# A change to a kernel

A Trainium2 kernel in raw Bass for eight cores. Each change is traced through the code before it is run; then its result is given, and at the end why.

## The inputs

From the reference program:

~~~python
D_MODEL = 2048
BATCH = 4
SEQ = 2048
DEPTH = 1
PLE_DIM = 256
EPS = 1e-6
NEG = -1e30
POOL_WIDTH = D_MODEL // 2
POOL_WINDOWS = (2, 4, 8, 16)
POOL_GROUPS = len(POOL_WINDOWS)
POOL_GROUP_DIM = POOL_WIDTH // POOL_GROUPS
HEAD_DIM = 128
N_HEADS = (D_MODEL // 2) // HEAD_DIM
N_KV_GROUPS = 2
HEADS_PER_GROUP = N_HEADS // N_KV_GROUPS
NSA_WIDTH = N_HEADS * HEAD_DIM
KV_WIDTH = N_KV_GROUPS * HEAD_DIM
N_BRANCH = 3
IN_WIDTH = POOL_WIDTH + NSA_WIDTH + 6 * KV_WIDTH + N_HEADS * N_BRANCH
ATTN_SCALE = HEAD_DIM ** -0.5
CMP_BLOCK = 32
CMP_STRIDE = 16
CMP_HIDDEN = 128
SEL_BLOCK = 64
N_SELECT = 16
SEL_QCHUNK = 32
WINDOW = 512
WIN_QBLOCK = 128
ROPE_THETA = 500000.0
ROPE_DIM = HEAD_DIM // 4
D_FF = -(-8 * D_MODEL // (3 * 256)) * 256
kernel_name = "hymba_pool_nsa_swiglu_ple"
def setup_inputs(seed: int = 0) -> dict:
    key = jax.random.key(seed)
    ks = jax.random.split(key, 24)
    f32 = jnp.float32
    L = DEPTH
    def nrm(k, shape, scale):
        return jax.random.normal(k, shape, f32) * scale
    def gain(k, shape):
        return 1.0 + 0.02 * jax.random.normal(k, shape, f32)
    return {
        'x': jax.random.normal(ks[0], (BATCH, SEQ, D_MODEL), f32),
        'p': jax.random.normal(ks[1], (DEPTH, BATCH, SEQ, PLE_DIM), f32),
        'in_norm_g': gain(ks[2], (L, D_MODEL)),
        'w_in': nrm(ks[3], (L, D_MODEL, IN_WIDTH), D_MODEL ** -0.5),
        'pool_w': nrm(ks[4], (L, POOL_GROUPS, POOL_GROUP_DIM, POOL_GROUP_DIM), POOL_GROUP_DIM ** -0.5),
        'pool_scale': gain(ks[5], (L, POOL_WIDTH)),
        'cmp_k_pe': nrm(ks[6], (L, CMP_BLOCK, HEAD_DIM), 0.02),
        'cmp_k_w1': nrm(ks[7], (L, CMP_BLOCK * HEAD_DIM, CMP_HIDDEN), (CMP_BLOCK * HEAD_DIM) ** -0.5),
        'cmp_k_w2': nrm(ks[8], (L, CMP_HIDDEN, HEAD_DIM), CMP_HIDDEN ** -0.5),
        'cmp_v_pe': nrm(ks[9], (L, CMP_BLOCK, HEAD_DIM), 0.02),
        'cmp_v_w1': nrm(ks[10], (L, CMP_BLOCK * HEAD_DIM, CMP_HIDDEN), (CMP_BLOCK * HEAD_DIM) ** -0.5),
        'cmp_v_w2': nrm(ks[11], (L, CMP_HIDDEN, HEAD_DIM), CMP_HIDDEN ** -0.5),
        'w_out': nrm(ks[12], (L, D_MODEL, D_MODEL), D_MODEL ** -0.5),
        'ffn_norm_g': gain(ks[13], (L, D_MODEL)),
        'w_gate': nrm(ks[14], (L, D_MODEL, D_FF), D_MODEL ** -0.5),
        'w_up': nrm(ks[15], (L, D_MODEL, D_FF), D_MODEL ** -0.5),
        'w_down': nrm(ks[16], (L, D_FF, D_MODEL), D_FF ** -0.5),
        'ple_norm_g': gain(ks[17], (L, D_MODEL)),
        'w_ple_gate': nrm(ks[18], (L, D_MODEL, D_MODEL), D_MODEL ** -0.5),
        'w_ple_proj': nrm(ks[19], (L, PLE_DIM, D_MODEL), PLE_DIM ** -0.5),
        'final_norm_g': gain(ks[20], (D_MODEL,)),
    }
~~~

## The kernel

This version passes the check below. Parts that the changes do not touch are left out, as marked.

~~~python
import numpy as np
from contextlib import ExitStack
import concourse.bass as bass
import concourse.mybir as mybir
from concourse.bass_utils import run_bass_kernel_spmd
F32 = mybir.dt.float32
BF16 = mybir.dt.bfloat16
AF = mybir.ActivationFunctionType
ALU = mybir.AluOpType
BIG = 1.0e30
SCALE = 128.0 ** -0.5
ARENA_BYTES = 212000
X_ORDER = [0, 1, 4, 6, 12, 2, 3, 5, 7, 13, 14, 15, 8, 9, 10, 11]
NQ_FF = [(0, 12), (12, 22), (22, 34), (34, 44)]
class Signal:
    def __init__(self, sem, counts, counted):
        self.sem = sem
        self.counts = counts
        self.counted = counted
        self.n = 0
    def up(self, point):
        self.n += 1
        self.counts[point] = self.n
        return self.sem, 1
    def landed(self, point):
        self.n += 16
        self.counts[point] = self.n
        return self.sem, 16
    def at(self, point):
        return self.sem, self.counts[point] if self.counted else 1
class Arena:
    def __init__(self, nc, nbytes):
        self.nbytes = nbytes
        self.t = nc.alloc_sbuf_tensor("arena", [128, nbytes // 4], F32)
# ... lines 35 to 51 left out
    def __init__(self, arena, start, end, name=""):
        self.a = arena
        self.p = start
        self.end = end
        self.name = name
    def take(self, shape, dtype=F32, parts=128):
        n = int(np.prod(shape)) * (2 if dtype == BF16 else 4)
        n = (n + 31) // 32 * 32
        off = self.p
        self.p += n
        assert self.p <= self.end, ("carver overflow", self.name, self.p, self.end)
        return self.a.view(off, shape, dtype, parts)
def plan_projection():
    plan = []
# ... lines 66 to 68 left out
    begun, moved = [], []
    def bank(group, b=None):
        if b is None:
            b = turn[0] % 5
            turn[0] += 1
        before = tenant.get(b)
        tenant[b] = group
        return b, before
    def outer(kind, lts, banks, dcs):
        plan.append(("mm", kind, tuple(lts), tuple(banks), tuple(dcs)))
    def ev_a(kind, lt, b):
        sl = None
        if kind != 1:
            sl = stages[0] % 2
            stages[0] += 1
        plan.append(("eva", kind, lt, b, sl, stages[0] - 1))
        return sl, stages[0] - 1
    def ev_b(kind, lt, sl, nth):
        if kind != 1:
            plan.append(("evb", kind, lt, sl, nth))
    def step(new=None):
        done = None
        if begun:
            kind, lt, b = begun.pop(0)
            done = (kind, lt) + ev_a(kind, lt, b)
        if moved:
            ev_b(*moved.pop(0))
        if done is not None:
            moved.append(done)
        if new is not None:
            begun.append(new)
    def proj(kind, lt, extra=()):
        b, before = bank((kind, lt))
        outer(kind, (lt,), ((b, before),), range(16))
        step((kind, lt, b))
        plan.extend(extra)
    t4 = (0, 1, 2, 3)
    b0 = [bank((0, lt), lt) for lt in t4]
    b1 = [bank((1, lt), 4 + lt) for lt in range(3)]
    for j in range(8):
        plan.append(("prep", 0, j))
        outer(0, t4, b0, (2 * j, 2 * j + 1))
        if j >= 4:
            outer(1, t4[0:3], b1, (2 * j - 8, 2 * j - 7))
        if j == 3:
            plan.append(("consts", 0))
    plan.append(("stat1", 0))
    outer(1, t4[0:3], b1, range(8, 16))
    e = [(0, lt) + ev_a(0, lt, lt) for lt in (0, 1)]
    for lt in range(3):
        ev_a(1, lt, 4 + lt)
    ev_b(*e[0])
    ev_b(*e[1])
    plan.append(("prep", 1, 0))
    e += [(0, lt) + ev_a(0, lt, lt) for lt in (2, 3)]
    outer(1, (3,), (bank((1, 3), 0),), range(16))
    ev_a(1, 3, 0)
    prepared = {(1, 0)}
    turn[0] = 1
    def prep(ch, j):
        if ch < 4 and (ch, j) not in prepared:
            prepared.add((ch, j))
            return [("prep", ch, j)]
        return []
    for ch in (1, 2, 3):
        lts = [4 * ch + i for i in range(4)]
        banks = [bank((0, lt)) for lt in lts]
        for j in range(8):
            plan.extend(prep(ch, j))
            if ch == 1 and j < 2:
                ev_b(*e[2 + j])
            outer(0, lts, banks, (2 * j, 2 * j + 1))
            if j == 0:
                step()
        if ch == 1:
            plan.append(("consts", 1))
        b = bank((1, lts[0]))
        outer(1, lts[0:1], (b,), range(0, 6))
        plan.append(("stat1", ch))
        begun.extend((0, lt, bb[0]) for lt, bb in zip(lts, banks))
        step()
        outer(1, lts[0:1], (b,), range(6, 16))
        step((1, lts[0], b[0]))
        plan.extend(prep(ch + 1, 0))
        spread = {2: ([("diag", 0)], [("bcast", 0), ("diag", 1)], [("bcast", 1)]),
                  3: ([("diag", 2)], [("bcast", 2), ("diag", 3)], [("bcast", 3)])}.get(ch, ([], [], []))
        proj(1, lts[1], spread[0])
        plan.extend(prep(ch + 1, 1))
        proj(1, lts[2], prep(ch + 1, 2) + spread[1])
        step()
        proj(1, lts[3], prep(ch + 1, 3) + spread[2])
# ... lines 160 to 163 left out
    for lt in range(16):
# ... lines 165 to 168 left out
        b, before = bank((5, i))
# ... lines 170 to 177 left out
FRATE = 80.0 / 150.0
AHEAD = 3
def plan_attention():
# ... lines 181 to 187 left out
        at = {}
# ... lines 189 to 204 left out
    for gi in range(4):
        for q in range(4):
            for cc in range(2):
                n = (gi * 4 + q) * 2 + cc
                fill += [("u0", n), ("u1", n)]
                if cc == 1 and waiting:
                    fill.append(("yp", waiting.pop(0)))
            waiting.append(gi * 4 + q)
    fill.append(("yp", waiting.pop(0)))
    plan = []
# ... lines 215 to 231 left out
    def on7(what):
        plan.append(what + (held7[0],))
        held7[0] = what
# ... lines 235 to 275 left out
    plan = []
    later = []
    count = {"n": 0, "sq": 0, "mid": 0, "norm": 0, "gu": 0, "dn": 0, "ss": 0, "gs": 0, "out": 0}
    def take(key):
        count[key] += 1
        return count[key] - 1
    def square(first):
        if first is None:
            return None
        return (take("sq"), "last" if first == "last" else "first" if first else take("mid"))
    def nsum(pc):
        return lambda: plan.append(("ns", take("norm"), pc))
    def nscale(pc, gi, out=False):
        def f():
            k = count["norm"] - 1
            base = None
            if out:
                base = count["out"]
                count["out"] += 16
            plan.append(("nb", k, pc))
            later.extend(("nx", k, pc, gi, m, base) for m in range(16))
        return f
    def flush():
        plan.extend(later)
        del later[:]
    def blocks(todo, hooks, rate=2):
        for i, f in enumerate(todo):
            f()
            plan.extend(later[:rate])
            del later[:rate]
            for h in hooks.get(i, ()):
                h()
    def o_block(q, mm, t):
        def f():
            m = X_ORDER[q * 4 + mm]
            plan.append(("o", take("n"), q, mm, m, t, square("last" if q == 3 and mm == 3 else q == 0 and mm == 0)))
        return f
# ... lines 313 to 318 left out
    def g_block(g, half, ci, t):
        def f():
            n = take("n")
            take("n")
            gu_last[g] = n
            plan.append(("g", n, g, half, ci, t, take("ss")))
        return f
    def load_gu(g):
        plan.append(("ldg", g, gu_last.get(g - 2)))
    def load_dn(fq, mq):
        k = take("dn")
        plan.append(("ldd", k, fq, mq, dn_last.get(k - 2)))
        return k
    def d_block(k, fq, mq, mm, t, sq):
        def f():
            n = take("n")
            dn_last[k] = n
            c0, c1 = NQ_FF[fq]
            plan.append(("d", n, k, mm, mq * 4 + mm, t, c1 - c0, square(sq(mq * 4 + mm))))
        return f
    for fq, (c0, c1) in enumerate(NQ_FF):
# ... lines 340 to 370 left out
    def f_block(q, mm, pc):
        def f():
            n = take("n")
            take("n")
            m = q * 4 + mm
            plan.append(("f", n, q, mm, m, pc, take("gs"), square("last" if m == 15 else m == 0)))
        return f
# ... lines 378 to 395 left out
NPG = 6
GRP = [(0, 3), (3, NPG), (NPG, 9), (9, 12), (12, 16)]
PIECES = {0: (0, 0, 512), 1: (1, 0, 512), 2: (1, 0, 256), 3: (1, 256, 512)}
NOT_ = 14
def emit(counts, counted):
    nc = bass.Bass("TRN2", target_bir_lowering=False)
    def din(name, shape):
        return nc.dram_tensor(name, list(shape), F32, kind="ExternalInput").ap()
# ... lines 404 to 433 left out
    out_d = nc.dram_tensor("out", [16, 128, 1024], F32, kind="ExternalOutput").ap()
    st = ExitStack()
    A = Arena(nc, ARENA_BYTES)
    ps = [st.enter_context(nc.psum_tensor(f"ps{i}", [128, 512], F32)) for i in range(8)]
    psb = [p[:].bitcast(BF16) for p in ps]
    def signal(name):
        return Signal(st.enter_context(nc.semaphore(name)), counts.setdefault(name, {}), counted)
    def flat(ap):
        return ap.rearrange("p a b -> p (a b)")
    CONST_END = 26624
    CC = Carver(A, 0, CONST_END, "const")
    tri = CC.take([3, 128], BF16)
    ident = tri[:, 0, :]
# ... lines 447 to 457 left out
    GF_OFF = CC.p
# ... lines 459 to 470 left out
    kcmpT = CC.take([2, 128], BF16)
    vcmp1 = CC.take([2, 164], BF16)
    PC = Carver(A, CONST_END, ARENA_BYTES, "persist")
    Q_OFF = PC.p
    qT = PC.take([2, 8, 4, 128], BF16)
    K_OFF = PC.p
    kall = PC.take([8, 2048], BF16)
    v1 = PC.take([4, 16, 132], BF16)
    YMIX_OFF = PC.p
# ... lines 480 to 484 left out
    SLOT = {"A": T0 + 65536, "B": YMIX_OFF + 16384, "C": Q_OFF}
    END0 = T0 + 65536 + 16384
    xs = [A.view(YMIX_OFF + 4096 * i, [2, 512]) for i in range(4)]
    TK = Carver(A, K_OFF, K_OFF + 16384, "prep")
    sqb = [TK.take([2, 512]) for _ in range(2)]
    acc2 = TK.take([2, 512])
    accF = TK.take([512])
    diag0 = TK.take([4, 128])
    EC = Carver(A, END0, ARENA_BYTES, "end")
    stage = [EC.take([4, 128], BF16) for _ in range(2)]
    rtmp = [EC.take([4, 32]) for _ in range(2)]
    rtmp2 = [EC.take([4, 32]) for _ in range(2)]
    GFC = Carver(A, GF_OFF, GF_OFF + 8192, "gfc")
    rstdB = GFC.take([8, 144])
    hid = GFC.take([3, 256])
    SMC = Carver(A, CC.p, CONST_END, "small")
# ... lines 501 to 505 left out
    kph = kall[:, 4:8].rearrange("p r (l n) -> p r l n", l=16)
# ... lines 507 to 510 left out
    AC = Carver(A, K_OFF + 16384, K_OFF + 32768, "attn")
# ... lines 512 to 516 left out
    PT = [A.view(END0 + 1024 * i, [4, 128], BF16) for i in range(4)]
    HID_OFF = GF_OFF + 4608
# ... lines 519 to 526 left out
    D_END = CONST_END + 65536
# ... lines 528 to 535 left out
    TMP = Carver(A, 768, 12288, "tmp")
    sq = [TMP.take([512]) for _ in range(2)]
    acc = [TMP.take([512]) for _ in range(2)]
    diagr = TMP.take([4, 128])
    sqL = flat(diagr)
    GF = Carver(A, GF_OFF, GF_OFF + 8192, "gf")
# ... lines 542 to 547 left out
    og = A.view(T0, [16, 256], F32)
# ... lines 549 to 563 left out
    l_dn = [signal(f"l_dn{i}") for i in range(2)]
    l_dx = signal("l_dx")
    l_pg = [l_wo[q] for q in range(4)]
    l_pp = [l_wU[q] for q in range(4)]
    d_out = [l_h[k] for k in range(14)]
    d_og = [l_h[14], l_h[15], l_cos, l_sin, l_selb]
    pe_grp, pe_tr, pe_st, pe_bc, pe_cb, pe_hid, pe_co = (signal("pe_" + n) for n in "grp tr st bc cb hid co".split())
    pe_s, pe_c1, pe_pv, pe_yt, pe_neg, pe_u, pe_yp = (signal("pe_" + n) for n in "s c1 pv yt neg u yp".split())
    pe_blk, pe_ns, pe_nb = (signal("pe_" + n) for n in "blk ns nb".split())
    a_sq, a_xg, a_ev, a_rt, a_bc, a_cb, a_hid, a_z, a_gate = (signal("a_" + n) for n in "sq xg ev rt bc cb hid z gate".split())
    a_exp, a_yp, a_sq2, a_ns, a_sg, a_gain, a_bcS = (signal("a_" + n) for n in "exp yp sq2 ns sg gain bcS".split())
    v_xg, v_acc, v_st, v_rsc, v_dg, v_rt, v_rope, v_ev, v_co = (signal("v_" + n) for n in "xg acc st rsc dg rt rope ev co".split())
    v_rs, v_o1, v_o2, v_c1, v_top, v_sel, v_neg, v_yt, v_u, v_fin = (signal("v_" + n) for n in "rs o1 o2 c1 top sel neg yt u fin".split())
    v_add, v_mul, v_nr, v_nd, v_nx, v_fm, v_og = (signal("v_" + n) for n in "add mul nr nd nx fm og".split())
    p_one, p_v1, p_cmp, p_y, p_gelu, p_neg, p_u, p_acc, p_og = (signal("p_" + n) for n in "one v1 cmp y gelu neg u acc og".split())
    P1 = plan_projection()
    P2, end_yt, nbank = plan_attention()
    P3 = plan_rest(end_yt)
    def sync(s):
        def load_x(n):
            s.dma_start(out=flat(xs[n % 4]), in_=xin_d[n]).then_inc(*l_xs[n % 4].landed(n))
        s.dma_start(out=flat(gcol), in_=gcol_d).then_inc(*l_gcol.landed(0))
        for n in range(4):
            load_x(n)
        for step in P1:
            if step[0] == "prep":
                n = step[1] * 8 + step[2]
                if n + 4 < 32:
# ... lines 592 to 603 left out
        def load_h(m):
            s.dma_start(out=flat(hres[m]), in_=xT_d[m]).then_inc(*l_h[m].landed("h"))
        score_of = {}
        value_of = {}
        for step in P2:
# ... lines 609 to 628 left out
        for step in P3:
# ... lines 630 to 641 left out
            elif step[0] == "tail":
                for gi, (m0, m1) in enumerate(GRP):
                    if m0 < NPG:
                        s.wait_ge(*p_og.at(m1 - 1))
                    else:
                        s.wait_ge(*v_og.at(m1 - 1))
                    s.dma_start(out=out_d[m0:m1, :, 768:1024].rearrange("m p t -> p m t"), in_=og[:, m0:m1]).then_inc(*d_og[gi].landed(("og", gi)))
        for n in range(18, 32):
            s.wait_ge(*d_out[n % NOT_].at(("o", n)))
        for gi in range(5):
            s.wait_ge(*d_og[gi].at(("og", gi)))
        s.nop()
    def gpsimd(p):
        p.memset(ones_f, 1.0).then_inc(*p_one.up(0))
        p.memset(nstt[:, 7, :], 1e-6).then_inc(*p_one.up(1))
        def load_w(slot, key):
            w, src = {"A": wA, "B": wB, "C": wC}[slot], wB_d[key]
            for u in range(4):
                p.dma_start(out=flat(w[:, 4 * u:4 * u + 4, :]), in_=src[:, 2048 * u:2048 * (u + 1)]).then_inc(*l_w[slot, u].landed(key))
        load_w("A", 0)
        p.dma_start(out=flat(tri), in_=c_tri_d).then_inc(*l_tri.landed(0))
        load_w("B", 1)
        p.memset(v1[:, :, :, 128:132], 1.0).then_inc(*p_v1.up(0))
        load_w("C", 2)
        for kv, (w1d, w2d, ped) in enumerate([(w1k_d, w2k_d, pek_d), (w1v_d, w2v_d, pev_d)]):
            p.dma_start(out=peT[kv], in_=ped).then_inc(*l_pe[kv].landed(0))
            if kv == 0:
                p.wait_ge(*a_xg.at(31))
                p.wait_ge(*v_xg.at(31))
            p.dma_start(out=flat(w1[kv]), in_=w1d).then_inc(*l_w1[kv].landed(0))
            p.dma_start(out=w2[kv], in_=w2d).then_inc(*l_w2[kv].landed(0))
        p.memset(vcmp1, 0.0).then_inc(*p_cmp.up("v"))
        p.memset(kcmpT, 0.0).then_inc(*p_cmp.up("k"))
        for g in range(2):
            p.wait_ge(*p_cmp.at("v"))
            p.dma_start(out=vcmp1[:, g, 129:161], in_=c_overlap_d).then_inc(*l_ovl[g].landed(0))
            p.wait_ge(*l_ovl[g].at(0))
            p.memset(vcmp1[0:127, g, 128:129], 1.0).then_inc(*p_cmp.up(("one", g)))
        p.wait_ge(*pe_grp.at((0, 15)))
        load_w("A", 3)
        p.wait_ge(*pe_grp.at((1, 15)))
        load_w("B", 4)
        p.dma_start(out=cvalid, in_=c_cvalid_d).then_inc(*l_cval.landed(0))
        p.dma_start(out=flat(Emat), in_=c_E_d).then_inc(*l_E.landed(0))
        for step in P1:
            if step[0] == "hid" and step[2] == 1:
                kv = step[1]
                p.wait_ge(*a_hid.at((kv, 1)))
                p.tensor_tensor(out=y_, in0=y_, in1=x_, op=ALU.mult).then_inc(*p_y.up((kv, 0)))
                p.wait_ge(*p_y.at((kv, 0)))
                p.tensor_tensor(out=y_, in0=y_, in1=x_, op=ALU.add).then_inc(*p_y.up((kv, 1)))
            elif step[0] == "gelu":
                kv = step[1]
                p.wait_ge(*a_z.at(kv))
                for g in range(2):
                    p.tensor_tensor(out=geluT[:, 2 * kv + g, 0:127], in0=z_[:, 127 * g:127 * g + 127], in1=x_[:, 127 * g:127 * g + 127], op=ALU.mult).then_inc(*p_gelu.up((kv, g)))
        p.wait_ge(*p_gelu.at((1, 1)))
        p.dma_start(out=flat(wgates), in_=wG_d).then_inc(*l_wg.landed(0))
        p.wait_ge(*pe_hid.at(1))
        p.dma_start(out=poolw.rearrange("p a b c -> p (a b c)"), in_=poolw_d).then_inc(*l_pw.landed(0))
        p.memset(negT.rearrange("p a b c -> p (a b c)"), 0.0).then_inc(*p_neg.up(0))
        def load_u(c):
            p.dma_start(out=flat(Uc[c % 4]), in_=wU_d[c]).then_inc(*l_wU[c % 4].landed(c))
# ... lines 705 to 707 left out
        for step in P2:
            if step[0] == "u1":
# ... lines 710 to 714 left out
                while sh < 2 << gi:
# ... lines 716 to 719 left out
                    else:
                        p.wait_ge(*p_u.at((n, k - 1)))
                    dst = sbuf2[k % 2]
                    p.tensor_tensor(out=dst[:, :, sh:144], in0=cur[:, :, sh:144], in1=cur[:, :, 0:144 - sh], op=ALU.add).then_inc(*p_u.up((n, k)))
                    cur = dst
                    sh *= 2
# ... lines 726 to 734 left out
        def load_gu(g):
            i = (g % 2) * 2
            p.dma_start(out=flat(wgu[i]), in_=wg_d[g]).then_inc(*l_gu[i].landed(g))
            p.dma_start(out=flat(wgu[i + 1]), in_=wu_d[g]).then_inc(*l_gu[i + 1].landed(g))
# ... lines 739 to 743 left out
        for step in P3:
            if step[0] in ("o", "d", "f"):
                how = step[-1]
                if how is not None and how[1] not in ("first", "last"):
# ... lines 748 to 752 left out
                    if added is not None:
                        p.wait_ge(*p_acc.at(added))
                    added = k
                    p.tensor_tensor(out=a_, in0=a_, in1=sq[k % 2][:, 0:c1 - c0], op=ALU.add).then_inc(*p_acc.up(k))
            elif step[0] == "ldg":
                g, blk = step[1:]
# ... lines 759 to 776 left out
            elif step[0] == "tail":
                p.wait_ge(*a_bcS.at(0))
                for m in range(NPG):
                    p.tensor_tensor(out=og[:, m], in0=hres[m][:, 1, 256:512], in1=bcS, op=ALU.mult).then_inc(*p_og.up(m))
    def scalar(a):
        def square_x(n):
            k = n % 2
            a.wait_ge(*l_xs[n % 4].at(n))
            if n % 8 == 0:
                if n:
                    a.wait_ge(*v_acc.at(("F", n // 8 - 1)))
                a.activation(out=acc2, in_=xs[n % 4], func=AF.Square).then_inc(*a_sq.up(n))
            else:
                if n > 2:
                    a.wait_ge(*v_acc.at(n - 2 if (n - 2) % 8 else n - 4))
                a.activation(out=sqb[k], in_=xs[n % 4], func=AF.Square).then_inc(*a_sq.up(n))
        for step in P1:
            if step[0] == "prep":
                _, ch, j = step
                n = ch * 8 + j
                d = 2 * j + 1
                square_x(n)
                if n == 0:
                    a.wait_ge(*l_gcol.at(0))
                a.activation(out=xg[:, d, ch * 512:(ch + 1) * 512], in_=xs[n % 4][:, 1, :], func=AF.Copy, scale=gcol[:, 3, d:d + 1]).then_inc(*a_xg.up(n))
            elif step[0] == "stat1":
                ch = step[1]
                a.wait_ge(*v_st.at(ch))
# ... lines 805 to 809 left out
            elif step[0] == "eva":
# ... lines 811 to 814 left out
                if kind == 1:
                    if lt == 0:
                        a.wait_ge(*p_v1.at(0))
                    a.activation(out=v1[:, :, lt, 0:128], in_=p4, func=AF.Copy, scale=rsc[:, lt:lt + 1]).then_inc(*a_ev.up((kind, lt)))
                else:
                    if nth >= 2:
                        a.wait_ge(*pe_tr.at(nth - 2))
                    a.activation(out=stage[sl], in_=p4, func=AF.Copy, scale=rsc[:, lt:lt + 1]).then_inc(*a_ev.up((kind, lt)))
            elif step[0] == "bias":
                kv = step[1]
                a.wait_ge(*pe_cb.at(kv))
                a.activation(out=cbias[:, kv, 0:1], in_=ps[7][:, 508 + kv:509 + kv], func=AF.Copy).then_inc(*a_cb.up(kv))
            elif step[0] == "hid" and step[2] == 1:
# ... lines 828 to 831 left out
                else:
                    a.wait_ge(*p_gelu.at((0, 1)))
                a.activation(out=x_, in_=ps[7][:, 0:254], func=AF.Identity, bias=cbias[:, kv, 0:1]).then_inc(*a_hid.up((kv, 0)))
                a.wait_ge(*a_hid.at((kv, 0)))
                a.activation(out=y_, in_=x_, func=AF.Square, scale=0.044715 ** 0.5).then_inc(*a_hid.up((kv, 1)))
            elif step[0] == "gelu":
                kv = step[1]
                a.wait_ge(*p_y.at((kv, 1)))
                a.activation(out=z_, in_=y_, func=AF.Sigmoid, scale=1.5957691216057308).then_inc(*a_z.up(kv))
            elif step[0] == "gate":
# ... lines 842 to 848 left out
        for step in P2:
# ... lines 850 to 876 left out
        def square(how, n, m, pc):
# ... lines 878 to 886 left out
            else:
                k = how[1]
                dst = sq[k % 2][:, 0:c1 - c0]
                if k >= 2:
                    a.wait_ge(*p_acc.at(k - 2))
            a.activation(out=dst, in_=h, func=AF.Square).then_inc(*a_sq2.up(how[0]))
        for step in P3:
# ... lines 894 to 927 left out
    def vector(v):
        for step in P1:
            if step[0] == "prep":
                _, ch, j = step
                n = ch * 8 + j
                d = 2 * j
                if n == 0:
                    v.wait_ge(*l_gcol.at(0))
                v.wait_ge(*l_xs[n % 4].at(n))
                v.tensor_scalar(out=xg[:, d, ch * 512:(ch + 1) * 512], in0=xs[n % 4][:, 0, :], scalar1=gcol[:, 3, d:d + 1], scalar2=None, op0=ALU.mult).then_inc(*v_xg.up(n))
                if j > 0:
                    v.wait_ge(*a_sq.at(n))
                    if j > 1:
                        v.wait_ge(*v_acc.at(n - 1))
                    v.tensor_tensor(out=acc2, in0=acc2, in1=sqb[n % 2], op=ALU.add).then_inc(*v_acc.up(n))
                if j == 7:
                    v.wait_ge(*v_acc.at(n))
                    v.tensor_tensor(out=accF, in0=acc2[:, 0, :], in1=acc2[:, 1, :], op=ALU.add).then_inc(*v_acc.up(("F", ch)))
            elif step[0] == "stat1":
                ch = step[1]
                v.wait_ge(*pe_st.at(ch))
                v.tensor_scalar(out=stt0[:, ch, 0:4], in0=ps[7][:, 0:4], scalar1=1.0 / 2048, scalar2=1e-6, op0=ALU.mult, op1=ALU.add).then_inc(*v_st.up(ch))
                v.wait_ge(*a_rt.at(ch))
                v.reciprocal(out=rsc[:, 4 * ch:4 * ch + 4], in_=stt0[:, ch, 4:8]).then_inc(*v_rsc.up(ch))
            elif step[0] == "diag":
                ch = step[1]
                if ch == 0:
# ... lines 955 to 960 left out
            elif step[0] == "eva" and step[1] != 1:
# ... lines 962 to 967 left out
                t1 = rtmp[sl][:, 0:nh]
                t2 = rtmp2[sl][:, 0:nh]
                r1 = rsc[:, lt:lt + 1]
                v.wait_ge(*a_ev.at((kind, lt)))
                if nth == 0:
                    v.wait_ge(*l_cos.at(0))
                    v.wait_ge(*l_sin.at(0))
                v.scalar_tensor_tensor(out=t1, in0=src[:, :, 0:32], scalar=r1, in1=c2, op0=ALU.mult, op1=ALU.mult).then_inc(*v_rt.up((nth, 0)))
                v.scalar_tensor_tensor(out=t2[:, :, 0:16], in0=src[:, :, 16:32], scalar=r1, in1=sA, op0=ALU.mult, op1=ALU.mult).then_inc(*v_rt.up((nth, 1)))
                v.scalar_tensor_tensor(out=t2[:, :, 16:32], in0=src[:, :, 0:16], scalar=r1, in1=sB, op0=ALU.mult, op1=ALU.mult).then_inc(*v_rt.up((nth, 2)))
                v.wait_ge(*v_rt.at((nth, 2)))
                v.tensor_tensor(out=stage[sl][:, 0:nh, 0:32], in0=t1, in1=t2, op=ALU.add).then_inc(*v_rope.up(nth))
            elif step[0] == "evb":
                _, kind, lt, sl, nth = step
                tb = 5 + sl
                pin = psb[tb][:, 0:512].rearrange("p (g t) -> p g t", g=4)
                v.wait_ge(*pe_tr.at(nth))
                if kind == 0:
                    v.tensor_copy(out=kph[:, :, :, 8 * lt:8 * lt + 8], in_=psb[tb][:, 0:512].rearrange("p (g n l) -> p g l n", g=4, l=16)).then_inc(*v_ev.up(nth))
                elif kind == 2:
                    v.tensor_copy(out=kall[:, 0:4, lt * 128:(lt + 1) * 128], in_=pin).then_inc(*v_ev.up(nth))
                else:
                    v.tensor_copy(out=qT[:, kind - 3, lt // 2], in_=pin).then_inc(*v_ev.up(nth))
            elif step[0] == "cout":
                g = step[1]
                v.wait_ge(*pe_co.at((g, 0)))
                if g == 0:
                    v.wait_ge(*p_cmp.at(("one", 1)))
                v.tensor_copy(out=kcmpT[:, g, 0:127], in_=ps[7][:, 0:127]).then_inc(*v_co.up((g, 0)))
                v.wait_ge(*pe_co.at((g, 1)))
                v.tensor_copy(out=vcmp1[0:127, g, 0:128], in_=ps[7][0:127, 128:256]).then_inc(*v_co.up((g, 1)))
            elif step[0] == "c1":
                importance_and_scale(v, 0)
            elif step[0] == "c1b":
                weigh_compressed(v, 0)
        for step in P2:
# ... lines 1004 to 1007 left out
            elif step[0] == "c2":
                oi = step[1]
                ii = oi % 2
                if oi == 4:
                    v.wait_ge(*l_selb.at(0))
                v.wait_ge(*v_c1.at(("imp", oi)))
                v.tensor_tensor(out=impb[ii], in0=impb[ii], in1=selbias[:, oi % 8, :], op=ALU.add).then_inc(*v_top.up((oi, 0)))
                v.wait_ge(*v_top.at((oi, 0)))
# ... lines 1016 to 1024 left out
            elif step[0] == "c3":
                oi = step[1]
                if oi == 4:
                    v.wait_ge(*p_neg.at(0))
                v.wait_ge(*pe_neg.at(oi))
                v.tensor_copy(out=negT[0:32, oi // 8, oi % 8 - 4], in_=psb[7][0:32, 512:640]).then_inc(*v_neg.up(oi))
            elif step[0] == "ev":
                oi, br = step[1:]
# ... lines 1033 to 1052 left out
            elif step[0] == "fin":
# ... lines 1054 to 1056 left out
                pl = pooled[(n // 2) % 2][:, cc, :]
                v.wait_ge(*p_u.at((n, gi)))
                if n >= 4:
                    v.wait_ge(*pe_yp.at(n // 2 - 2))
# ... lines 1061 to 1069 left out
        for step in P3:
# ... lines 1071 to 1115 left out
                    b = (base + m) % NOT_
                    if base + m >= NOT_:
                        v.wait_ge(*d_out[b].at(("o", base + m - NOT_)))
                    dst = outt[b][:, 0:c1 - c0]
                v.scalar_tensor_tensor(out=dst, in0=hres[m][:, t, c0:c1], scalar=gcol[:, gi, m:m + 1], in1=ps[7][:, 0:c1 - c0], op0=ALU.mult, op1=ALU.mult).then_inc(*v_nx.up((k, m)))
            elif step[0] == "tail":
                v.wait_ge(*a_bcS.at(0))
                for m in range(NPG, 16):
                    v.scalar_tensor_tensor(out=og[:, m], in0=hres[m][:, 1, 256:512], scalar=gcol[:, 2, m:m + 1], in1=ps[nb_last % 6][:, 0:256], op0=ALU.mult, op1=ALU.mult).then_inc(*v_og.up(m))
    def branch_scale(v, oi, br, dens):
        r_ = rs[scale_no[oi, br] % 2]
        s0 = (oi // 8) * 12 + br
        for i, (h0, h1, ap) in enumerate(dens):
            v.tensor_scalar(out=r_[:, 0, h0:h1], in0=ap, scalar1=1e-30, scalar2=None, op0=ALU.add).then_inc(*v_rs.up((oi, br, i)))
        v.wait_ge(*v_rs.at((oi, br, 1)))
        v.reciprocal(out=r_[:, 1, :], in_=r_[:, 0, :]).then_inc(*v_rs.up((oi, br, 2)))
        v.wait_ge(*v_rs.at((oi, br, 2)))
        if oi < 8 and br == 0:
            v.wait_ge(*a_gate.at(oi))
        v.tensor_tensor(out=r_[:, 2, :], in0=r_[:, 1, :], in1=gsig[:, oi % 8, s0:s0 + 10:3], op=ALU.mult).then_inc(*v_rs.up((oi, br, 3)))
        v.wait_ge(*v_rs.at((oi, br, 3)))
        return r_
    def cmp_at(oi, r):
        if oi == 0:
            return (7, 340) if r == 3 else (6, 161 * r)
        return 4 + r // 2, 161 * (r % 2)
    def importance_and_scale(v, oi):
# ... lines 1143 to 1148 left out
        if oi % 8 >= 4:
            ib = impb[oi % 2]
            for n, r in enumerate((2, 3, 0, 1)):
                b, c0 = cmp_at(oi, r)
                if n == 0:
                    v.tensor_scalar(out=ib, in0=ps[b][:, c0 + 129:c0 + 161], scalar1=r_[:, 1, r:r + 1], scalar2=None, op0=ALU.mult).then_inc(*v_c1.up(("i", oi, n)))
                else:
                    v.wait_ge(*v_c1.at(("i", oi, n - 1)))
                    v.scalar_tensor_tensor(out=ib, in0=ps[b][:, c0 + 129:c0 + 161], scalar=r_[:, 1, r:r + 1], in1=ib, op0=ALU.mult, op1=ALU.add).then_inc(*v_c1.up(("i", oi, n) if n < 3 else ("imp", oi)))
    def weigh_compressed(v, oi):
        r_ = rs[scale_no[oi, 0] % 2]
        for r in (2, 3, 0, 1):
            b, c0 = cmp_at(oi, r)
            v.tensor_scalar(out=oaccs[oi % 3][:, r, :], in0=ps[b][:, c0:c0 + 128], scalar1=r_[:, 2, r:r + 1], scalar2=None, op0=ALU.mult).then_inc(*v_c1.up((oi, r)))
    def transposed(v, oi):
        g, ot = oi // 8, oi % 8
        v.wait_ge(*pe_yt.at(oi))
        v.tensor_copy(out=ymixT[:, 8 + g * 4:12 + g * 4, ot * 128:(ot + 1) * 128], in_=psb[7][:, 0:512].rearrange("p (r t) -> p r t", r=4)).then_inc(*v_yt.up(oi))
    end_of = {(step[2], step[3]): step[1] for step in P2 if step[0] == "B" and step[5] == step[6] - 1}
    scale_no = {(0, 0): 0}
    for step in P2:
        if step[0] in ("c1", "ev"):
# ... lines 1171 to 1174 left out
    for i, step in enumerate(P3):
        if step[0] in ("o", "d", "f"):
# ... lines 1177 to 1180 left out
    def tensor(t):
        ready = set()
        scored7 = None
        def bank_left(before):
            if before is None:
                return
            if before[0] == 1:
                t.wait_ge(*a_ev.at(before))
            elif before[0] == 5:
                t.wait_ge(*a_gate.at(before[1]))
            else:
                t.wait_ge(*v_rope.at(rope_no[before]))
        for step in P1:
# ... lines 1194 to 1213 left out
            elif step[0] == "stat1":
                ch = step[1]
                t.wait_ge(*v_acc.at(("F", ch)))
                if ch == 0:
                    t.wait_ge(*p_one.at(0))
                else:
                    t.wait_ge(*v_st.at(ch - 1))
# ... lines 1221 to 1229 left out
                if ch:
                    t.wait_ge(*a_bc.at(ch - 1))
                t.matmul(ps[7][:, 0:288].rearrange("p (a b) -> p a b", a=2), lhsT=ones_f, rhs=flat(diag0).rearrange("p (a b) -> p a b", a=2)[:, :, 112:256],
                         start=True, stop=True).then_inc(*pe_bc.up(ch))
            elif step[0] == "evb":
                _, kind, lt, sl, nth = step
                t.wait_ge(*v_rope.at(nth))
                if nth == 0:
                    t.wait_ge(*l_tri.at(0))
                if nth < 2:
                    t.wait_ge(*a_ev.at((1, 1 + nth)))
                else:
                    t.wait_ge(*v_ev.at(nth - 2))
                if sl == 1 and ("c1b", 0) in ready:
                    t.wait_ge(*v_c1.at((0, 1)))
                for r in range(4):
                    mm = t.transpose(out=psb[5 + sl][:, r * 128:(r + 1) * 128], in_=stage[sl][:, r, :], identity=ident)
                mm.then_inc(*pe_tr.up(nth))
            elif step[0] == "bias":
                kv = step[1]
                t.wait_ge(*l_w1[kv].at(0))
                t.wait_ge(*l_pe[kv].at(0))
                if kv == 0:
                    t.wait_ge(*a_bc.at(3))
                else:
                    t.wait_ge(*a_cb.at(0))
# ... lines 1256 to 1258 left out
            elif step[0] == "hid":
                _, kv, half = step
                o = ps[7][:, 0:254].rearrange("p (g n) -> p g n", g=2)
                if kv == 0 and half == 0:
                    t.wait_ge(*a_cb.at(1))
                    t.wait_ge(*v_ev.at(15))
                elif half == 0:
                    t.wait_ge(*a_hid.at((0, 0)))
# ... lines 1267 to 1270 left out
            elif step[0] == "cout":
                g = step[1]
                if g == 0:
                    t.wait_ge(*l_w2[0].at(0))
                    t.wait_ge(*l_w2[1].at(0))
                    t.wait_ge(*p_gelu.at((1, 1)))
                    t.wait_ge(*a_hid.at((1, 0)))
                else:
# ... lines 1279 to 1291 left out
            elif step[0] == "c0":
                t.wait_ge(*v_co.at((1, 1)))
                t.wait_ge(*l_cval.at(0))
                t.wait_ge(*v_ev.at(copy_no[3, 1]))
                compressed_scores(t, 0, 7).then_inc(*pe_s.up(("c", 0)))
            elif step[0] == "c1":
                t.wait_ge(*a_exp.at(("c", 0)))
                t.wait_ge(*l_ovl[0].at(0))
                t.wait_ge(*l_ovl[1].at(0))
                t.wait_ge(*v_ev.at(copied6))
                compressed_values(t, 0)
            elif step[0] == "c1b":
                ready.add(("c1b", 0))
        def bank_free(k):
            if k >= 2:
                t.wait_ge(*a_exp.at(k - 2))
            else:
                bank_left(last_in[k])
        def left6(before):
            if before[0] == "u":
                t.wait_ge(*v_u.at(before[1]))
            elif before[0] == "yp":
                t.wait_ge(*a_yp.at((before[1], 1)))
            else:
                t.wait_ge(*v_c1.at((0, 1)))
                t.wait_ge(*v_ev.at(copied_all))
        def left7(before):
            if before[0] == "yt":
                t.wait_ge(*v_yt.at(before[1]))
            elif before[0] == "c3":
                t.wait_ge(*v_neg.at(before[1]))
            else:
                t.wait_ge(*v_c1.at((0, 3)))
        def transposes(oi):
            t.wait_ge(*v_o2.at((oi, 3)))
            for r in range(4):
                mm = t.transpose(out=psb[7][:, r * 128:(r + 1) * 128], in_=obf[oi % 2][:, r, :], identity=ident)
            mm.then_inc(*pe_yt.up(oi))
        for step in P2:
# ... lines 1331 to 1334 left out
            elif step[0] == "c1":
# ... lines 1336 to 1339 left out
                else:
                    t.wait_ge(*v_ev.at(copied_all))
                    bank_left(last_in[4])
                compressed_values(t, oi)
            elif step[0] == "c3":
                oi, before = step[1:]
                left7(before)
                t.wait_ge(*v_sel.at(oi))
                t.transpose(out=psb[7][0:32, 512:640], in_=selbf[oi % 2], identity=ident).then_inc(*pe_neg.up(oi))
            elif step[0] == "A":
                _, i, k, oi, br, kt, si, nst = step
# ... lines 1351 to 1355 left out
                if i == 0:
                    t.wait_ge(*v_ev.at(copied_all))
                    t.wait_ge(*a_ev.at((1, 15)))
                if chosen and si == 1:
                    t.wait_ge(*v_neg.at(oi))
# ... lines 1361 to 1369 left out
            elif step[0] == "B":
# ... lines 1371 to 1379 left out
                elif si == 0:
                    if oi < 15:
                        t.wait_ge(*v_c1.at((oi + 1, 1)))
                    else:
                        t.wait_ge(*v_o2.at((14, 3)))
# ... lines 1385 to 1434 left out
        for step in P3:
# ... lines 1436 to 1511 left out
            elif step[0] == "ns":
                _, k, pc = step
                tt, c0, c1 = PIECES[pc]
                nj = (c1 - c0) // 128
                t.wait_ge(*p_acc.at(summed[k][1]))
                t.wait_ge(*a_sq2.at(summed[k][0]))
                if k:
# ... lines 1519 to 1536 left out
    def compressed_scores(t, oi, b):
        g, ot = oi // 8, oi % 8
        t.matmul(ps[b][:], lhsT=kcmpT[:, g, :], rhs=qT[:, g, ot].rearrange("p r t -> p (r t)"), start=True, stop=False)
        m = cvalid[:, ot * 128:(ot + 1) * 128]
        return t.matmul(ps[b][:].rearrange("p (r t) -> p r t", r=4), lhsT=ident, rhs=m.unsqueeze(1).to_broadcast([128, 4, 128]), start=False, stop=True)
    def compressed_values(t, oi):
        for r in range(4):
            b, c0 = cmp_at(oi, r)
            t.matmul(ps[b][:, c0:c0 + 161], lhsT=PTc[oi % 2][:, r, :], rhs=vcmp1[:, oi // 8, 0:161], start=(r in ((0, 3) if oi == 0 else (0, 2))), stop=True, skip_group_check=True).then_inc(*pe_c1.up((oi, r)))
    rope_no = {(step[1], step[2]): step[5] for step in P1 if step[0] == "eva"}
    copy_no = {(step[1], step[2]): step[4] for step in P1 if step[0] == "evb"}
    copied_all = max(copy_no.values())
    last_in = {}
    copied6 = None
    for step in P1:
        if step[0] == "mm":
            for lt, (b, before) in zip(step[2], step[3]):
                last_in[b] = (step[1], lt)
        elif step[0] == "gate":
            last_in[step[2]] = (5, step[1])
        elif step[0] == "evb" and step[3] == 1 and ("c1", 0) not in last_in:
            copied6 = step[4]
        elif step[0] == "c1":
            last_in["c1", 0] = copied6
    exp_of = {step[1]: step[2] for step in P2 if step[0] == "A"}
    exp_no = {step[1]: step[2] for step in P2 if step[0] == "c0"}
    hidden = {}
    summed = {}
    ss = None
    order = {}
    for step in P3:
        if step[0] == "g":
            ss = step[6]
        elif step[0] == "d":
            hidden[step[2]] = ss
        if step[0] in ("o", "d", "f") and step[-1] is not None:
            pc = step[5]
            how = step[-1]
# ... lines 1575 to 1590 left out
def build():
    counts = {}
    emit(counts, False)
    return emit(counts, True)
def _tile_cols(W, c0, n):
    return np.ascontiguousarray(W[:, c0:c0 + n].reshape(16, 128, n).transpose(1, 0, 2).reshape(128, 16 * n))
def _consts(th):
    f32 = np.float32
    off = 128 * (1 - th)
    L = np.arange(2048)
# ... lines 1601 to 1606 left out
    def tokmaj(a):
        w = a.shape[1]
        return np.ascontiguousarray(a.reshape(16, 128, w).transpose(1, 0, 2).reshape(128, 16 * w))
# ... lines 1610 to 1622 left out
    E = np.zeros((128, 16, 128), f32)
    for kt in range(16):
        E[2 * kt + k // 64, kt, k] = 30000.0
    ident = np.eye(128, dtype=f32)
# ... lines 1627 to 1640 left out
def _own_local():
    return np.concatenate([np.arange(256 * i + 128, 256 * i + 256) for i in range(8)])
def _tile_wide(W):
    return np.ascontiguousarray(W.reshape(16, 128, 512).transpose(1, 0, 2).reshape(128, 16 * 512))
# ... lines 1645 to 1666 left out
    for fq, (c0, c1) in enumerate(NQ_FF):
# ... lines 1668 to 1692 left out
_NC_CACHE = {}
# ... lines 1694 to 1710 left out
~~~

## The check

Each version is built for the chip and then run in the instruction-level simulator with its race detector on. The run must end, and the outputs must be finite and agree with the reference within bounds. A version can fail by a data race, a semaphore race, a deadlock, NaN or inf, wrong values, a read of memory that it has not written, or a refusal by the build. The simulator fills memory that was never written with NaN and refuses most reads of bytes that still belong to an earlier tile. The race detector takes semaphore waits and drains, with what follows from them, as order. Queue order serves between TensorE's matmuls and transposes, except in the row-tile case below; on another engine it does not order a compute instruction's write after an earlier compute instruction's read, whatever the distance. It also counts as data races, when nothing orders them, two engines on one PSUM bank and 32-partition quadrant, reads included; two matmuls from different row tiles of one tiling mode into one bank and quadrant; and two Pool instructions in which different Q7 cores both read or both write the same 16 partitions, the cores being counted from each operand's start partition. A wait on an engine's compute instruction covers its earlier compute instructions. Most reads of SBUF or PSUM bytes last written under another tensor's name are refused, padding included.

## Change 1, to the kernel above

~~~diff
--- before.py
+++ after.py
@@ -103,45 +103,75 @@
         step((kind, lt, b))
         plan.extend(extra)
     t4 = (0, 1, 2, 3)
+    q1, q2, q3, q4 = (tuple(range(4 * i, 4 * i + 4)) for i in range(4))
     b0 = [bank((0, lt), lt) for lt in t4]
-    b1 = [bank((1, lt), 4 + lt) for lt in range(3)]
     for j in range(8):
         plan.append(("prep", 0, j))
         outer(0, t4, b0, (2 * j, 2 * j + 1))
-        if j >= 4:
-            outer(1, t4[0:3], b1, (2 * j - 8, 2 * j - 7))
         if j == 3:
             plan.append(("consts", 0))
     plan.append(("stat1", 0))
-    outer(1, t4[0:3], b1, range(8, 16))
     e = [(0, lt) + ev_a(0, lt, lt) for lt in (0, 1)]
-    for lt in range(3):
-        ev_a(1, lt, 4 + lt)
+    b4, b5, b6, b7 = (bank((0, 4 + i), b) for i, b in enumerate((4, 6, 0, 1)))
+    plan.append(("prep", 1, 0))
+    outer(0, (4, 5), (b4, b5), (0, 1))
     ev_b(*e[0])
+    e.append((0, 2) + ev_a(0, 2, 2))
+    plan.append(("prep", 1, 1))
+    outer(0, (4, 5), (b4, b5), (2, 3))
     ev_b(*e[1])
-    plan.append(("prep", 1, 0))
-    e += [(0, lt) + ev_a(0, lt, lt) for lt in (2, 3)]
-    outer(1, (3,), (bank((1, 3), 0),), range(16))
-    ev_a(1, 3, 0)
-    prepared = {(1, 0)}
+    e.append((0, 3) + ev_a(0, 3, 3))
+    outer(0, (6,), (b6,), (0, 1, 2, 3))
+    plan.append(("prep", 1, 2))
+    ev_b(*e[2])
+    outer(0, (7,), (b7,), (0, 1, 2, 3))
+    outer(0, (4, 5, 6, 7), (b4, b5, b6, b7), (4, 5))
+    ev_b(*e[3])
+    for j in range(3, 8):
+        plan.append(("prep", 1, j))
+        outer(0, (4, 5, 6, 7), (b4, b5, b6, b7), (2 * j, 2 * j + 1))
+    plan.append(("consts", 1))
+    v0, v1_ = bank((1, 0), 2), bank((1, 1), 3)
+    outer(1, (0, 1), (v0, v1_), q1)
+    plan.append(("stat1", 1))
+    outer(1, (0, 1), (v0, v1_), q2)
+    e = [(0, lt) + ev_a(0, lt, b) for lt, b in ((4, 4), (5, 6))]
+    plan.append(("prep", 2, 0))
+    v2 = bank((1, 2), 4)
+    outer(1, (2,), (v2,), q1 + q2)
+    ev_b(*e[0])
+    e.append((0, 6) + ev_a(0, 6, 0))
+    v3 = bank((1, 3), 6)
+    outer(1, (3,), (v3,), q1 + q2)
+    ev_b(*e[1])
+    e.append((0, 7) + ev_a(0, 7, 1))
+    v4 = bank((1, 4), 0)
+    outer(1, (4,), (v4,), q1 + q2)
+    ev_b(*e[2])
+    outer(1, (0, 1, 2, 3, 4), (v0, v1_, v2, v3, v4), q3)
+    ev_b(*e[3])
+    plan.append(("prep", 2, 1))
+    outer(1, (0, 1, 2, 3, 4), (v0, v1_, v2, v3, v4), q4)
+    for lt, b in ((0, 2), (1, 3), (2, 4), (3, 6), (4, 0)):
+        ev_a(1, lt, b)
+    prepared = {(1, j) for j in range(8)} | {(2, 0), (2, 1)}
     turn[0] = 1
     def prep(ch, j):
         if ch < 4 and (ch, j) not in prepared:
             prepared.add((ch, j))
             return [("prep", ch, j)]
         return []
-    for ch in (1, 2, 3):
+    proj(1, 5, prep(2, 2))
+    proj(1, 6, prep(2, 3))
+    proj(1, 7)
+    for ch in (2, 3):
         lts = [4 * ch + i for i in range(4)]
         banks = [bank((0, lt)) for lt in lts]
         for j in range(8):
             plan.extend(prep(ch, j))
-            if ch == 1 and j < 2:
-                ev_b(*e[2 + j])
             outer(0, lts, banks, (2 * j, 2 * j + 1))
             if j == 0:
                 step()
-        if ch == 1:
-            plan.append(("consts", 1))
         b = bank((1, lts[0]))
         outer(1, lts[0:1], (b,), range(0, 6))
         plan.append(("stat1", ch))
@@ -575,7 +605,7 @@
     v_xg, v_acc, v_st, v_rsc, v_dg, v_rt, v_rope, v_ev, v_co = (signal("v_" + n) for n in "xg acc st rsc dg rt rope ev co".split())
     v_rs, v_o1, v_o2, v_c1, v_top, v_sel, v_neg, v_yt, v_u, v_fin = (signal("v_" + n) for n in "rs o1 o2 c1 top sel neg yt u fin".split())
     v_add, v_mul, v_nr, v_nd, v_nx, v_fm, v_og = (signal("v_" + n) for n in "add mul nr nd nx fm og".split())
-    p_one, p_v1, p_cmp, p_y, p_gelu, p_neg, p_u, p_acc, p_og = (signal("p_" + n) for n in "one v1 cmp y gelu neg u acc og".split())
+    p_sum, p_one, p_v1, p_cmp, p_y, p_gelu, p_neg, p_u, p_acc, p_og = (signal("p_" + n) for n in "sum one v1 cmp y gelu neg u acc og".split())
     P1 = plan_projection()
     P2, end_yt, nbank = plan_attention()
     P3 = plan_rest(end_yt)
@@ -660,9 +690,22 @@
                 p.dma_start(out=flat(w[:, 4 * u:4 * u + 4, :]), in_=src[:, 2048 * u:2048 * (u + 1)]).then_inc(*l_w[slot, u].landed(key))
         load_w("A", 0)
         p.dma_start(out=flat(tri), in_=c_tri_d).then_inc(*l_tri.landed(0))
-        load_w("B", 1)
         p.memset(v1[:, :, :, 128:132], 1.0).then_inc(*p_v1.up(0))
-        load_w("C", 2)
+        p.memset(vcmp1, 0.0).then_inc(*p_cmp.up("v"))
+        p.memset(kcmpT, 0.0).then_inc(*p_cmp.up("k"))
+        for step in P1:
+            if step[0] == "prep":
+                _, ch, j = step
+                n = ch * 8 + j
+                if j > 0:
+                    p.wait_ge(*a_sq.at(n))
+                    if j > 1:
+                        p.wait_ge(*p_sum.at(n - 1))
+                    p.tensor_tensor(out=acc2[:, 1, :], in0=acc2[:, 1, :], in1=sqb[n % 2][:, 1, :], op=ALU.add).then_inc(*p_sum.up(n))
+                if n == 13:
+                    load_w("B", 1)
+                elif n == 23:
+                    load_w("C", 2)
         for kv, (w1d, w2d, ped) in enumerate([(w1k_d, w2k_d, pek_d), (w1v_d, w2v_d, pev_d)]):
             p.dma_start(out=peT[kv], in_=ped).then_inc(*l_pe[kv].landed(0))
             if kv == 0:
@@ -670,8 +713,6 @@
                 p.wait_ge(*v_xg.at(31))
             p.dma_start(out=flat(w1[kv]), in_=w1d).then_inc(*l_w1[kv].landed(0))
             p.dma_start(out=w2[kv], in_=w2d).then_inc(*l_w2[kv].landed(0))
-        p.memset(vcmp1, 0.0).then_inc(*p_cmp.up("v"))
-        p.memset(kcmpT, 0.0).then_inc(*p_cmp.up("k"))
         for g in range(2):
             p.wait_ge(*p_cmp.at("v"))
             p.dma_start(out=vcmp1[:, g, 129:161], in_=c_overlap_d).then_inc(*l_ovl[g].landed(0))
@@ -789,6 +830,7 @@
             else:
                 if n > 2:
                     a.wait_ge(*v_acc.at(n - 2 if (n - 2) % 8 else n - 4))
+                    a.wait_ge(*p_sum.at(n - 2 if (n - 2) % 8 else n - 4))
                 a.activation(out=sqb[k], in_=xs[n % 4], func=AF.Square).then_inc(*a_sq.up(n))
         for step in P1:
             if step[0] == "prep":
@@ -939,9 +981,10 @@
                     v.wait_ge(*a_sq.at(n))
                     if j > 1:
                         v.wait_ge(*v_acc.at(n - 1))
-                    v.tensor_tensor(out=acc2, in0=acc2, in1=sqb[n % 2], op=ALU.add).then_inc(*v_acc.up(n))
+                    v.tensor_tensor(out=acc2[:, 0, :], in0=acc2[:, 0, :], in1=sqb[n % 2][:, 0, :], op=ALU.add).then_inc(*v_acc.up(n))
                 if j == 7:
                     v.wait_ge(*v_acc.at(n))
+                    v.wait_ge(*p_sum.at(n))
                     v.tensor_tensor(out=accF, in0=acc2[:, 0, :], in1=acc2[:, 1, :], op=ALU.add).then_inc(*v_acc.up(("F", ch)))
             elif step[0] == "stat1":
                 ch = step[1]
@@ -979,11 +1022,11 @@
                 v.tensor_tensor(out=stage[sl][:, 0:nh, 0:32], in0=t1, in1=t2, op=ALU.add).then_inc(*v_rope.up(nth))
             elif step[0] == "evb":
                 _, kind, lt, sl, nth = step
-                tb = 5 + sl
-                pin = psb[tb][:, 0:512].rearrange("p (g t) -> p g t", g=4)
+                turned = psb[5][:, 512 * sl:512 * sl + 512]
+                pin = turned.rearrange("p (g t) -> p g t", g=4)
                 v.wait_ge(*pe_tr.at(nth))
                 if kind == 0:
-                    v.tensor_copy(out=kph[:, :, :, 8 * lt:8 * lt + 8], in_=psb[tb][:, 0:512].rearrange("p (g n l) -> p g l n", g=4, l=16)).then_inc(*v_ev.up(nth))
+                    v.tensor_copy(out=kph[:, :, :, 8 * lt:8 * lt + 8], in_=turned.rearrange("p (g n l) -> p g l n", g=4, l=16)).then_inc(*v_ev.up(nth))
                 elif kind == 2:
                     v.tensor_copy(out=kall[:, 0:4, lt * 128:(lt + 1) * 128], in_=pin).then_inc(*v_ev.up(nth))
                 else:
@@ -1236,14 +1279,10 @@
                 t.wait_ge(*v_rope.at(nth))
                 if nth == 0:
                     t.wait_ge(*l_tri.at(0))
-                if nth < 2:
-                    t.wait_ge(*a_ev.at((1, 1 + nth)))
-                else:
+                if nth >= 2:
                     t.wait_ge(*v_ev.at(nth - 2))
-                if sl == 1 and ("c1b", 0) in ready:
-                    t.wait_ge(*v_c1.at((0, 1)))
                 for r in range(4):
-                    mm = t.transpose(out=psb[5 + sl][:, r * 128:(r + 1) * 128], in_=stage[sl][:, r, :], identity=ident)
+                    mm = t.transpose(out=psb[5][:, (4 * sl + r) * 128:(4 * sl + r + 1) * 128], in_=stage[sl][:, r, :], identity=ident)
                 mm.then_inc(*pe_tr.up(nth))
             elif step[0] == "bias":
                 kv = step[1]
@@ -1298,10 +1337,8 @@
                 t.wait_ge(*a_exp.at(("c", 0)))
                 t.wait_ge(*l_ovl[0].at(0))
                 t.wait_ge(*l_ovl[1].at(0))
-                t.wait_ge(*v_ev.at(copied6))
+                bank_left(last_in[6])
                 compressed_values(t, 0)
-            elif step[0] == "c1b":
-                ready.add(("c1b", 0))
         def bank_free(k):
             if k >= 2:
                 t.wait_ge(*a_exp.at(k - 2))
@@ -1314,7 +1351,6 @@
                 t.wait_ge(*a_yp.at((before[1], 1)))
             else:
                 t.wait_ge(*v_c1.at((0, 1)))
-                t.wait_ge(*v_ev.at(copied_all))
         def left7(before):
             if before[0] == "yt":
                 t.wait_ge(*v_yt.at(before[1]))
@@ -1547,17 +1583,12 @@
     copy_no = {(step[1], step[2]): step[4] for step in P1 if step[0] == "evb"}
     copied_all = max(copy_no.values())
     last_in = {}
-    copied6 = None
     for step in P1:
         if step[0] == "mm":
             for lt, (b, before) in zip(step[2], step[3]):
                 last_in[b] = (step[1], lt)
         elif step[0] == "gate":
             last_in[step[2]] = (5, step[1])
-        elif step[0] == "evb" and step[3] == 1 and ("c1", 0) not in last_in:
-            copied6 = step[4]
-        elif step[0] == "c1":
-            last_in["c1", 0] = copied6
     exp_of = {step[1]: step[2] for step in P2 if step[0] == "A"}
     exp_no = {step[1]: step[2] for step in P2 if step[0] == "c0"}
     hidden = {}
~~~

### Trace

1. Hunks in order.
 - `plan_projection`: chunk 0 now runs only kind 0. Chunk 1 is unrolled by hand on banks 4, 6, 0, 1, and values 0 to 4 go on banks 2, 3, 4, 6, 0. The loop keeps `ch in (2, 3)`.
 - Signals: `p_sum` is added.
 - `gpsimd`: the memsets of `vcmp1` and `kcmpT` move up. A loop over preps adds the second half of `acc2`. Loads B and C move to n = 13 and n = 23.
 - `scalar`: `square_x` gains a wait on `p_sum`.
 - `vector`: it adds only `acc2[:, 0, :]`, and `accF` waits on `p_sum`.
 - `vector` and `tensor`, `evb`: the transposes go to `psb[5]`, columns 512*sl to 512*sl+511. The waits for n < 2 and for `v_c1` go.
 - `tensor`, P1 `c1`: it uses `bank_left(last_in[6])`. `left6` loses one wait, and `copied6` is removed.

2. Are the new PSUM groups built on free banks? Banks 4 and 6 have no tenant before (0,4) and (0,5). Bank 0 held (0,0) and bank 1 held (0,1), so `before` leads to `v_rope` 0 and 1. Values 0 and 1 take banks 2 and 3 after (0,2) and (0,3). Values 2, 3, 4 take 4, 6, 0 after (0,4), (0,5), (0,6). With `turn[0] = 1`, `proj(1,5)` takes bank 1 after (0,7), then banks 2 and 3 follow after (1,0) and (1,1). Chunk 2 takes 4, 0, 1, 2 after (1,2), (1,4), (1,5), (1,6). Each `before` is covered by `bank_left`, provided the partly left out `mm` branch calls it for each group.

3. Does the split accumulation race? Scalar writes both halves of `acc2` at n = 0, 8, 16, 24. At n = 1 Pool waits `a_sq.at(1)`, which covers n = 0. At n = 2 it also waits `p_sum.at(1)`. At n = 7 vector waits `p_sum.at(7)` before `accF`, and scalar waits `v_acc` ("F", 0) before overwriting `acc2` at n = 8. `sqb`: n = 3 waits for 1; n = 10 turns 8 into 6, the last even user; n = 9 waits for 7. Both vector and Pool are waited for. The operands are SBUF float32, legal on Pool. Every element is added by one engine only, so the sums hold.

4. Can the moved loads deadlock? B is issued once `a_sq` 13 has arrived, and preps through 15, with the plan steps before them, wait for nothing that needs load B. Kind 1 matmuls begin after that. C follows n = 23. The last preps, 24 to 31, need no later Pool work: their positions in the plan come before or beside matmuls on A and B, both issued. `load_w("A", 3)` comes after the loop and waits `pe_grp` (0,15), which needs no earlier Pool item beyond those. `p_cmp` "v" now rises early, and the later overlay loads still wait on it. No cycle appears in the printed lines.

5. Do the early `vcmp1` and `kcmpT` memsets collide with anything? They lie in the constant carver, not the prep area, and `cout` still waits `p_cmp.at(("one", 1))`, a later Pool instruction that covers both. That closes.

6. P1 `c1` writes bank 6 columns. The last P1 matmul tenant of bank 6 is (1,3), so `bank_left` waits `a_ev` (1,3). Rope reads of (0,5) on bank 6 were ordered before (1,3) was built. No transpose goes there now, so the waits dropped from `left6` and `c1` match the move.

7. The transposes now share bank 5. Each `ps[i]` is 128 by 512 float32, 2 KiB, one bank, and `psb[5][:, 512 * sl:512 * sl + 512]` splits that one bank by columns. The Trainium skill's PSUM page says that a TensorE write and a VectorE read on the same bank and quadrant collide even at disjoint columns. Is transpose k therefore ordered after the vector copy k-1, which reads the other half? The tensor waits are `v_rope.at(nth)` and, for nth >= 2, `v_ev.at(nth - 2)`. Neither names copy k-1. It could still be covered if vector issued copy k-1 before rope k, or if tensor waited meanwhile for a later vector instruction.

8. First trips. Vector order: rope 0, rope 1, prep 8, copy 0, rope 2, prep 9, copy 1, rope 3, prep 10, copy 2, copy 3. Tensor order: transpose 0, matmuls of d = 2, 3, transpose 1, matmuls of group 6, transpose 2, matmuls of group 7 and d = 4, 5, transpose 3. Before transpose 1 the matmuls use `xg` of n = 9. If they wait `v_xg` 9 (that branch is left out), the wait covers copy 0, since vector issues prep 9 later. The pair 0/1 closes in that way.

9. Pair 1/2. Group 6 uses `dcs` 0 to 3, which are n = 8 and 9, and bank 0, whose tenant is (0,0), `v_rope` 0. Then transpose 2 waits `v_rope` 2 and `v_ev` 0. On vector, copy 1 follows both rope 2 and prep 9. Prep 10, the first thing after it that tensor's operands would need, is consumed only by `dcs` (4, 5), after transpose 2. Copy 1 waits `pe_tr` 1, which gives only transpose 1 before copy 1. No printed line puts copy 1 before transpose 2. The `mm` branch is not fully visible, so a trip with less dependence on it is worth running.

10. Middle trip, chunk 2. `begun` holds (0,8) to (0,11). The first `step()` after `stat1` issues eva 8. The next issues eva 9 then evb 8. `proj(1, 9)` issues its matmuls, then eva 10 and evb 9. Vector order is rope 8, rope 9, copy 8, rope 10, copy 9. Tensor order is transpose 8, matmuls of (1,9), transpose 9. Those matmuls take bank 4, tenant (0,8), so they wait `v_rope` 8, and their `xg` chunk was already consumed in full by (1,8). Prep (3,0) is between but its data is not used by (1,9). Transpose 9 waits `v_rope` 9 and `v_ev` 7. Both can be satisfied while copy 8 is still ahead or running. So TensorE writes bank 5 columns 512 to 1023 while VectorE reads columns 0 to 511, all four quadrants.

11. Could an indirect path close it? Rope 9 waits `a_ev` for (0,9), and scalar for nth = 9 waits `pe_tr` 7; neither reaches copy 8. A signal from vector after copy 8, such as rope 10 or `v_ev` 8, is first awaited by transpose 10. `diag` 0 and its `bcast` come after evb 9. The pattern repeats in the steady pipeline, because `step` always issues `ev_a` of k before `ev_b` of k-1, and bank turns wait only for groups well behind. The two-deep wait fitted two banks, 5 and 6; it does not fit one.

12. Ranking. The accumulation split, the weight loads and the bank tenants close. Bank 5 does not: transpose k and copy k-1 share a bank and quadrants with no order between them, and the detector counts that as a data race whatever the columns. The forecast is a PSUM bank conflict, first possible around transpose 2 against copy 1 and recurring in chunk 2 between transpose 9 and copy 8. Values are not reached as the first failure.

Verdict before the run: it fails with a data race (chance of passing: 7 in 100).

### Result

The version failed with a data race.

~~~text
PsumBankConflict: PSUM bank conflict (core 0): DVE READ(ps5) and the earlier PE WRITE(ps5) both use PSUM bank 5, partitions 0-31, and nothing orders them: the earlier instruction is PE instruction #92 and engine DVE is only synchronized with PE instructions through #84.
Prior Instruction I-1133 :  PE Matmult out=[dt.bfloat16@ps5_set+384:[[1024, 128], [1, 128]]] in=[dt.bfloat16@arena_set:[[106000, 128], [1, 128]], dt.bfloat16@arena_set+104320:[[106000, 128], [1, 128]]] start_tensor_calc=True stop_tensor_calc=True is_transpose=True tile_size=(128, 128) tile_position=(0, 0)  update:S[pe_tr]++1
Current Instruction I-13497 : DVE TensorCopy out=[dt.bfloat16@arena_set+29704:[[106000, 128], [128, 64], [1, 8]]] in=[dt.bfloat16@ps5_set+512:[[1024, 128], [128, 4], [1, 16], [16, 8]]]  update:S[v_ev]++1
~~~

## Trying a fix

Steps 7 and 9 found it. DVE's copy 1 reads `ps5_set+512`. PE #92 ends transpose 2 at `+384`: its wait reaches #84, then four group 6 matmuls and four transposes follow. Each transpose must wait for the immediately preceding copy, as bank 5 is now shared.

~~~diff
--- before.py
+++ after.py
@@ -1280,6 +1280,6 @@
                 if nth == 0:
                     t.wait_ge(*l_tri.at(0))
-                if nth >= 2:
-                    t.wait_ge(*v_ev.at(nth - 2))
+                if nth >= 1:
+                    t.wait_ge(*v_ev.at(nth - 1))
                 for r in range(4):
                     mm = t.transpose(out=psb[5][:, (4 * sl + r) * 128:(4 * sl + r + 1) * 128], in_=stage[sl][:, r, :], identity=ident)
~~~

Transpose k now follows copy k-1, and copy k already waits for `pe_tr` k, so bank 5 is touched by one engine at a time. Copy k-1 stands earlier in the plan and needs only transpose k-1 and earlier vector work, so no cycle appears. No count or space changes. What remains is a second fault in the moved loads, the split sum or the left-out `mm` branch, which the trace found closed as far as printed. Chance of passing: 87 in 100.

The patched version passed the check.

The pass confirms that waiting for `v_ev.at(nth - 1)` cures the fault in the simulator; the patched version was not run on a chip. It gives up the overlap of transpose k with copy k-1. Separate banks, 5 and 6, would mend only the later transposes: bank 6 holds group (0, 5) when transpose 2 runs, then value 3, and later `c1` needs it. The reported pair would still need its wait. Counting group 6 as four matmuls rests on the left-out `mm` branch; the message's numbers fit.

## Why change 1 failed

The rule is on the Trainium skill's PSUM page and in the check: a TensorE write and a VectorE read in one bank and quadrant collide even at disjoint columns. In the kernel before change 1, `tb = 5 + sl` gave two banks, and that protected the same two-deep wait. By that page a chip is harmed when the accesses overlap: an error status and mostly wrong read data.

The trace in hindsight. Steps 7 and 9 decided it and hold: step 7 had the rule, and step 9 named the pair that the message reports.

Steps 2, 8 and 9 leaned on the left-out `mm` branch. The message settles step 9's doubt, since no wait there orders the pair; the closing of pair 0/1 fits but is not separately reported. The chunk 2 case in steps 10 and 11, transpose 9 against copy 8, follows from the printed plan, but the failing run stopped earlier. The patched version orders that pair too, and its pass bears out the closings in steps 2 to 5 for the simulator.

To carry over. When a change folds two PSUM double buffers into column halves of one bank, check that each TensorE write is ordered after the VectorE read of the other half before it, by a direct wait or through a chain of waits, and that each read is ordered after the write before it. By itself, a wait two trips back is enough only for buffers in separate banks or separate quadrants.
